# A change to a kernel

A Trainium2 kernel in raw Bass. Each change is traced through the code before it is run; then its result is given, and at the end why.

## The inputs

From the reference program:

~~~python
D_MODEL = 1024
BATCH = 1
SEQ = 256
DEPTH = 2
DEC_BATCH = 8
DEC_SEQ = 4
PAST_LEN = 2048
PAGE_SIZE = 128
MIX_A = D_MODEL // 2
SSM_GROUP = 16
NG_A = MIX_A // SSM_GROUP
SSM_STATE = 64
MIX_B = D_MODEL - MIX_A
HD_B = 64
NH_B = MIX_B // HD_B
CHUNK = 128
MIX_WIDTH = MIX_A + MIX_B
IN_WIDTH = MIX_A + 2 * MIX_B
D_FF = ((8 * D_MODEL // 3 + 63) // 64) * 64
N_EXPERTS = 8
TOP_K = 2
D_FF_EXPERT = D_FF // 2
N_DENSE = (DEPTH + 1) // 2
N_MOE = DEPTH // 2
EPS = 1e-6
DT_MIN = 1e-3
DT_MAX = 1e-1
kernel_name = "hybrid_s5_gmlp_decoder_step"
~~~

The reference program's inputs, by name, type and shape:

~~~text
x_prompt: float32 [1, 256, 1024]
x_sample: float32 [8, 4, 1024]
state_ssm_re: float32 [2, 8, 32, 64]
state_ssm_im: float32 [2, 8, 32, 64]
norm_mix: float32 [2, 1024]
w_in: float32 [2, 1024, 1536]
ssm_a_re: float32 [2, 32, 64]
ssm_a_im: float32 [2, 32, 64]
ssm_log_dt: float32 [2, 32]
ssm_b_re: float32 [2, 32, 64, 16]
ssm_b_im: float32 [2, 32, 64, 16]
ssm_c_re: float32 [2, 32, 16, 64]
ssm_c_im: float32 [2, 32, 16, 64]
ssm_d: float32 [2, 32, 16]
glu_w: float32 [2, 32, 16, 32]
glu_b: float32 [2, 32, 32]
sgu_w: float32 [2, 8, 128, 128]
sgu_b: float32 [2, 8, 128]
sgu_ln_g: float32 [2, 8, 64]
sgu_ln_b: float32 [2, 8, 64]
out_norm_a: float32 [2, 512]
out_norm_b: float32 [2, 512]
w_out: float32 [2, 1024, 1024]
norm_ffn: float32 [2, 1024]
ffn_w_gate: float32 [1, 1024, 2752]
ffn_w_up: float32 [1, 1024, 2752]
ffn_w_down: float32 [1, 2752, 1024]
router_w: float32 [1, 1024, 8]
router_b: float32 [1, 8]
moe_w_gate: float32 [1, 8, 1024, 1376]
moe_w_up: float32 [1, 8, 1024, 1376]
moe_w_down: float32 [1, 8, 1376, 1024]
norm_final: float32 [1024]
~~~

## The kernel

This version passes the check below. Parts that the changes do not touch are left out, as marked.

~~~python
from contextlib import ExitStack
import numpy as np
import concourse.bass as bass
from concourse import mybir
F32 = mybir.dt.float32
F32R = mybir.dt.float32r
I32 = mybir.dt.int32
U32 = mybir.dt.uint32
ALU = mybir.AluOpType
ACT = mybir.ActivationFunctionType
AX = mybir.AxisListType
P = 128
DEPTH = 2
DM = 1024
KT = DM // P
BS, LS = 8, 4
NSAMP = BS * LS
NPROMPT = 256
T = NSAMP + NPROMPT
# ... lines 20 to 32 left out
FT = 11
# ... lines 34 to 55 left out
X_MOE = 32
# ... lines 57 to 69 left out
MPAIRS = 5
DOWN_ORDER = ([(0, range(4)), (1, range(4)), (0, range(4, KT)), (1, range(4, KT))]
# ... lines 72 to 77 stand in the diff
LEAD = KT
PER = 2 * KT + FT
# ... lines 80 to 86 stand in the diff
OUT_BANKS = ((0, 6, 4, 1, 2, 7, 6, 4), (0, 6, 4, 1, 0, 1, 0, 1))
OUT_AFTER = ((0, 0, 0, 0, 0, 0, 2, 3), (0, 0, 0, 0, 1, 4, 5, 6))
WARM_START = 18
SCATTER_BANK = (3, 4, 5, 6, 7, 6, 7, 6)
ADD_AT = (3, 4, 5, 7)
END_DVE, END_POOL = (0, 1, 2, 4, 6), (3, 5, 7)
END_BANK = (3, 4, 5, 0, 1, 2, 6, 7)
assert len(STEPS) == PER and 2 * PER % NSLOT == 0 and NSLOT > LEAD
def by_pool(n):
    return (n + SHIFT) % NSPLIT in POOL_SLOTS
def lows_before(n, pool):
    return sum(by_pool(a) == pool for a in range(n))
# ... lines 99 to 105 stand in the diff
    return sum(moe_by_pool(a) == pool and not (final and small_step(a)) for a in range(n))
# ... lines 107 to 114 stand in the diff
    return P if kk < FT - 1 else FF - P * (FT - 1)
def build(nc, x_d, consts_d, cols_d, misc_d, w_in_d, w_out_d, b_d, c_d, glu_d, ln_d, wst_d, wss_d,
# ... lines 117 to 119 left out
    with ctx:
# ... lines 121 to 130 left out
        G = sb("G", KT * IN_W)
# ... lines 132 to 138 left out
        D = sb("D", FT * DM)
# ... lines 140 to 143 left out
        hbr, = over(("hbr", KT * T, F32R))
        hb = sb("hb", KT * T)
# ... lines 146 to 226 left out
        h_h = Md[:, 2 * FT * T:].rearrange("p (k t) -> p k t", t=T)
# ... lines 228 to 231 left out
        het_h = Me[:, 6144:7552].rearrange("p (k s) -> p k s", k=FT)
        het_l = Me[:, 7552:8960].rearrange("p (k s) -> p k s", k=FT)
        ye_h, ye_l = Me[:, 6144:7168], Me[:, 7552:8576]
        oh = Me[:, 8960:9728].rearrange("p (t s) -> p t s", t=3)
        sgt = Me[:, 9728:10016]
        he = M[:, 10016:11392]
        gslot = M[:, 11392:11393]
        xend = U[:, 0:KT * T].rearrange("p (k t) -> p k t", t=T)
        stage = D[:, 2048:3072].rearrange("p (k s) -> p k s", k=KT)
        pair_x = [hb[:, 0:1024].rearrange("p (k s) -> p k s", k=KT), stage]
        pair_het = M[:, 6144:7552].rearrange("p (k s) -> p k s", k=FT)
        goh = D[:, 3072:3456].rearrange("p (t s) -> p t s", t=3)
        hg_h, hg_l = [[b[:, c:c + 1024].rearrange("p (k s) -> p k s", k=KT) for b in (hbr, hgb)] for c in (0, 1024)]
        def raw_half(n):
            s = n % NSLOT
            where, k = (wraw_g, s) if s < 4 else (wraw_u, s - 4) if s < 8 else (wraw_d, 0)
            return where[:, k * SLOT:k * SLOT + FF]
        def halves(n):
            s = n % NSLOT
            where, k = (wrnd_g, s) if s < 4 else (wrnd_u, s - 4) if s < 8 else (wrnd_d, 0)
            return where[:, k * SLOT + FF:(k + 1) * SLOT], where[:, k * SLOT:k * SLOT + FF]
        def raw_pair(n):
            s = n % NSLOT
# ... lines 255 to 271 left out
        def extent(step):
            return (rows(step[1]), DM) if step[0] == "down" else (P, FF)
        small = G[:, 11008:11168]
# ... lines 275 to 303 left out
        ps = ctx.enter_context(nc.psum_tensor("ps", [P, 8, 512], F32))
# ... lines 305 to 329 left out
        w_in_slot = [sem(f"w_in_slot{j}") for j in range(NSLOT)]
        w_hi = sem("w_hi")
        w_lo_dve = sem("w_lo_dve")
        w_lo_pool = sem("w_lo_pool")
        w_used = sem("w_used")
# ... lines 335 to 346 left out
        xadd = sem("xadd")
# ... lines 348 to 422 left out
        oh_ready = sem("oh_ready")
# ... lines 424 to 426 left out
        gather_mm = sem("gather_mm")
        hgh_ready = sem("hgh_ready")
        hgl_ready = sem("hgl_ready")
        hgbh_ready = sem("hgbh_ready")
        hgbl_ready = sem("hgbl_ready")
        egu_mm = sem("egu_mm")
        esilu_ready = sem("esilu_ready")
        he_ready = sem("he_ready")
        etr_mm = sem("etr_mm")
        heth_ready = sem("heth_ready")
        hetl_ready = sem("hetl_ready")
# ... lines 438 to 447 left out
            eng.wait_ge(lo_pool if pool else lo_dve, lows_before(n, pool) + 1)
        def upto(i, pair, n):
# ... lines 450 to 455 stand in the diff
        def loops(eng):
            return eng.value_load(ni_sb[0:1, 0:1], min_val=1, max_val=1 + MORE)
        block = ctx.enter_context(nc.Block())
        @block.sync
        def _(sp):
# ... lines 461 to 463 left out
            def load_in(l):
# ... lines 465 to 490 left out
                sp.dma_start(D[:, 9216:10240], ln_d[l]).then_inc(mix_in, 16)
# ... lines 492 to 510 left out
            for l in range(DEPTH):
# ... lines 512 to 518 left out
                if l == 0:
                    for n in range(DENSE):
# ... lines 521 to 525 left out
                        kind, a, kh, r, w = dense_chunk(n)
                        f0 = n // HALF_CHUNKS * FF
                        if kind == "down":
                            src = ffn_d_d[0, f0 + a * P:f0 + a * P + r, :]
                            dst = raw_slot(n)[0:r, 0:w]
                        else:
                            f0 += 2 * P * a
                            src = (ffn_g_d if kind == "gate" else ffn_u_d)[0].rearrange("(k p) f -> p k f", p=P)
                            if a < MPAIRS:
                                src = src[:, 4 * kh:4 * kh + 4, f0:f0 + 2 * P]
                                dst = raw_slot(n)[:, 0:w].rearrange("p (k f) -> p k f", k=4)
                            else:
                                src = src[:, :, f0:f0 + rows(FT - 1)]
                                dst = raw_slot(n)[:, 0:w].rearrange("p (k f) -> p k f", k=KT)
                        sp.dma_start(dst, src).then_inc(raw_in[n % NRAW], 16)
                    load_in(1)
            def source(e, row, step):
                kind, k = step
# ... lines 544 to 559 stand in the diff
            sp.wait_ge(y_mm, 4 * DEPTH)
            sp.wait_ge(wo_mm, 8 * DEPTH)
            sp.wait_ge(ids_ready, 1)
            lead = expert_at(slice(0, 1))
            for n in range(NSLOT):
                load_expert_chunk(*lead, n)
# ... lines 566 to 587 stand in the diff
                    sp.dma_start(y_d[:, k, :], h[:, k, :]).then_inc(out_done, 16)
            sp.wait_ge(out_done, 16 * KT)
        @block.gpsimd
        def _(pool):
# ... lines 592 to 596 left out
            def low(n):
                r, w = dense_chunk(n)[3:]
                hi, lo = split_slot(n)
                pool.wait_ge(hi_done, n + 1)
# ... lines 601 to 607 stand in the diff
                                   ALU.subtract).then_inc(w_lo_pool, 1)
# ... lines 609 to 619 left out
            def rotation(l, n, q):
# ... lines 621 to 624 left out
                if n > 1:
                    pool.wait_ge(pw_ready, (len(ROT_STEPS) - 1) * l + ROT_STEPS.index(n))
# ... lines 627 to 636 left out
            for l in range(DEPTH):
# ... lines 638 to 702 left out
                for n in range(DENSE if l == 0 else 0):
# ... lines 704 to 707 left out
                    if n in ROT_AT:
                        rotation(1, ROT_STEPS[ROT_AT.index(n)], sv_ahead)
# ... lines 710 to 714 left out
            pool.memset(tok_h[2 * NSAMP:P, 0, :].bitcast(F32), 0.0).then_inc(tokz_ready, 1)
# ... lines 716 to 728 stand in the diff
                pool.wait_ge(sq_ready, 48 + k + 1)
# ... lines 730 to 736 left out
        def _(act):
            def squares(src, dst, k0, wait):
                for k in range(src.shape[1]):
                    wait(k)
                    act.activation(dst[:, k0 + k, :], src[:, k, :], ACT.Square).then_inc(sq_ready, 1)
            def root(n, b, width, dst):
                act.wait_ge(ms_mm, n + 1)
                act.activation(dst, bank(b), ACT.Sqrt, bias=eps[:, 0:1], scale=1.0 / width).then_inc(sd_ready, 1)
            def high(n):
                r, w = dense_chunk(n)[3:]
                act.wait_ge(raw_in[n % NRAW], 16 * (n // NRAW + 1))
                if n >= NSPLIT:
# ... lines 749 to 755 stand in the diff
                n = (MPAIRS + 1) * hf + p
                nb, r = (2, P) if p < MPAIRS else (1, rows(FT - 1))
# ... lines 758 to 760 left out
            def hidden_high(hf, p):
                n = (MPAIRS + 1) * hf + p
                nb, r = (2, P) if p < MPAIRS else (1, rows(FT - 1))
                buf = (sg, rs)[n % 2][0:r, 0:nb * T].rearrange("p (b t) -> p b t", b=nb)
                act.wait_ge(hid_ready, n + 1)
                act.activation(hid_h[0:r, 2 * p:2 * p + nb, :], buf, ACT.Copy).then_inc(hidh_ready, 1)
# ... lines 767 to 778 left out
            for l in range(DEPTH):
# ... lines 780 to 792 left out
                if l:
                    squares(x, sq0[1], 0, lambda k: act.wait_ge(xadd, X_DENSE[1] + k + 1))
# ... lines 795 to 798 left out
                if l == 0:
                    squares(x, sq0[0], 0, lambda k: act.wait_ge(x_in[k // 4], 16))
                    for k in range(KT):
                        act.activation(h[:, k, :], x[:, k, :], ACT.Copy, scale=col(0, "norm_mix", k)).then_inc(h_ready, 1)
# ... lines 803 to 806 left out
                act.activation(sbias[32:33, :], sb_raw, ACT.Copy).then_inc(bias_high, 1)
                act.wait_ge(rt_mm, l + 1)
                for t, (_, n) in enumerate(TILES):
                    act.activation(r_tok[0:n, t:t + 1], ps[0:n, 7, T + t:T + t + 1], ACT.Copy).then_inc(rt_ready, 1)
# ... lines 811 to 813 left out
                act.activation(CPX[:, 1, :, 0, :], CPX[:, 1, :, 0, :], ACT.Copy, scale=-1.0).then_inc(cn_ready, 1)
                act.wait_ge(ua_ready, 4 * (l + 1))
                for lag in range(CH):
# ... lines 817 to 820 left out
                    if lag == 0:
                        act.wait_ge(vp_mm, l + 1)
                        act.activation(vpart, ps[:, 4, :], ACT.Copy).then_inc(vp_ready, 1)
# ... lines 824 to 828 left out
                for n in range(2 * MT):
                    r, q = divmod(n, MT)
                    act.wait_ge(bt_mm, 8 * l + n + 1)
                    act.activation(BT[:, r, 4 * q:4 * q + 4, :],
                                   ps[:, n % 4, :].rearrange("p (n s) -> p n s", n=4),
                                   ACT.Copy).then_inc(bt_ready, 1)
# ... lines 835 to 853 left out
                for pp in range(4):
                    a, b = 32 * pp, 32 * pp + 32
                    act.activation(Kt[a:b, :, :, a:b], ps[a:b, 0, :].rearrange("p (q s f) -> p q s f", q=MT, s=CH),
                                   ACT.Copy).then_inc(kc_ready, 1)
# ... lines 858 to 873 left out
                for k in range(KT):
                    act.wait_ge(xadd, X_OUT[l] + k + 1)
                    act.activation(sq2[:, k, :], x[:, k, :], ACT.Square).then_inc(sq_ready, 1)
                    if l == 0:
                        act.wait_ge(h_ready, 16 + k + 1)
                        act.activation(h_h[:, k, :], hx[:, k, :], ACT.Copy).then_inc(hh_ready, 1)
# ... lines 880 to 903 left out
            for n in TOK_ORDER:
                src, f = tok_bank(n)
                t, w = n // 2, TILES[n // 2][1]
                act.activation(tok_h[0:w, t, f], src, ACT.Copy, scale=inv[0:w, t:t + 1]).then_inc(tokh_ready, 1)
# ... lines 908 to 911 left out
            for r in range(4):
                act.wait_ge(gather_mm, r + 1)
                both = ps[:, LEAD_BANK[r], :].rearrange("p (k s) -> p k s", s=2 * P)
                act.activation(hg_h[0][:, 2 * r:2 * r + 2, :], both[:, :, 0:P], ACT.Copy)
                act.activation(hg_h[1][:, 2 * r:2 * r + 2, :], both[:, :, P:2 * P], ACT.Copy).then_inc(hgh_ready, 1)
# ... lines 917 to 920 left out
            more = loops(act)
            for n in range(LEAD + ACT_AHEAD - 4, LEAD + ACT_AHEAD):
                moe_high(n)
            def gate_silu(i, a, n0):
                act.wait_ge(w_used, upto(i, 2 * PER, n0))
                for b, (f0, f1) in enumerate(FCH):
                    act.activation(he[:, f0:f1], ps[:, b, 0:f1 - f0], ACT.Silu).then_inc(esilu_ready, 1)
            def hidden_rows(i, a, dst):
                for b in range(3):
                    act.wait_ge(etr_mm, each(i, a, 3, b + 1))
                    m = 4 if b < 2 else 2
                    hh = act.activation(dst[:, 4 * b:4 * b + m, :],
                                        ps[:, 3 + b, 0:m * P].rearrange("p (k s) -> p k s", s=P), ACT.Copy)
                    if b == 2:
# ... lines 935 to 968 stand in the diff
                for b in range(2):
                    act.activation(ye_h[:, 512 * b:512 * b + 512], ps[:, 6 + b, :], ACT.Copy,
                                   scale=gslot).then_inc(yeh_ready, 1)
# ... lines 972 to 981 stand in the diff
            for k in range(1, KT, 2):
                if k in END_DVE:
                    act.wait_ge(h_ready, 40 + END_DVE.index(k) + 1)
                else:
                    act.wait_ge(yend_ready, END_POOL.index(k) + 1)
                act.dma_start(y_d[:, k, :], h[:, k, :]).then_inc(out_done, 16)
        @block.tensor
        def _(pe):
# ... lines 990 to 1006 left out
            for l in range(DEPTH):
# ... lines 1008 to 1020 left out
                if l:
                    pe.wait_ge(xadd, X_DENSE[1] + 8)
# ... lines 1023 to 1083 left out
                for ft in range(MT):
# ... lines 1085 to 1093 left out
                    pair = slice(2 * ft, 2 * ft + 2)
# ... lines 1095 to 1175 left out
                if l == 0:
                    pe.wait_ge(xadd, X_OUT[0] + 5)
                    for hf in range(2):
                        n = HALF_CHUNKS * hf
                        for p in range(MPAIRS + 1):
# ... lines 1181 to 1185 left out
                            for z in range(2):
                                if hf and p < 2:
                                    pe.wait_ge(xadd, X_DENSE[0] + 4 * p + 2 * z + 2)
                                for k0 in range(0, KT, nk):
                                    wait_low(pe, n)
                                    w_hi, w_lo = [w[:, 0:nk * nb * r].rearrange("p (k f) -> p k f", k=nk)
# ... lines 1192 to 1205 left out
                        for kk, ms in DOWN_ORDER:
                            wait_low(pe, n + kk)
                            pe.wait_ge(hidl_ready, (MPAIRS + 1) * hf + kk // 2 + 1)
                            w_hi, w_lo = split_slot(n + kk)
# ... lines 1210 to 1246 left out
            def gather(r, b):
                for k in (2 * r, 2 * r + 1):
                    o = bank(b, 2 * P, (k % 2) * 2 * P)
                    f = slice(k * P, (k + 1) * P)
                    for t in (1, 2):
                        pe.matmul(o, tok_h[:, t, f], oh[:, t, :], start=(t == 1), stop=False)
                        pe.matmul(o, tok_l[:, t, f], oh[:, t, :], start=False, stop=False)
                    mm = pe.matmul(o, tok_h[:, 0, f], oh[:, 0, :], start=False, stop=True)
                mm.then_inc(gather_mm, 1)
            def gate_or_up(n, i, hg, k, b0, final=False):
                wait_halves(pe, n, i, final)
                w_hi, w_lo = halves(n)
                for b, (f0, f1) in enumerate(FCH):
                    o = ps[:, b0 + b, 0:f1 - f0]
                    pe.matmul(o, hg_h[hg][:, k, :], w_hi[:, f0:f1], start=(k == 0), stop=False)
                    pe.matmul(o, hg_h[hg][:, k, :], w_lo[:, f0:f1], start=False, stop=False)
                for b, (f0, f1) in enumerate(FCH):
                    mm = pe.matmul(ps[:, b0 + b, 0:f1 - f0], hg_l[hg][:, k, :], w_hi[:, f0:f1],
                                   start=False, stop=(k == KT - 1))
                    if b0 == 3 and k == KT - 1 and b < 2:
                        mm.then_inc(egu_mm, 1)
                mm.then_inc(w_used, 1)
            def small_gate_or_up(n, i, u, k, b0):
                pe.wait_ge(w_in_slot[n % NSLOT], upto(i, 16 * (2 * PER // NSLOT), slot_bytes(n, True)))
                w = raw_pair(n)
                for b, (f0, f1) in enumerate(FCH):
                    for g in range(2):
                        own = slice(SMALL * g, SMALL * (g + 1))
                        mm = pe.matmul(ps[own, b0 + b, 0:f1 - f0], pair_x[u][:, k, own], w[g][:, f0:f1],
                                       start=(k == 0), stop=(k == KT - 1))
                    if b0 == 3 and k == KT - 1 and b < 2:
                        mm.then_inc(egu_mm, 1)
                mm.then_inc(w_used, 1)
            def small_down(n, i, k):
                pe.wait_ge(w_in_slot[n % NSLOT], upto(i, 16 * (2 * PER // NSLOT), slot_bytes(n, True)))
                w, r = raw_pair(n), rows(k)
                for z in range(2):
                    for g in range(2):
                        own = slice(SMALL * g, SMALL * (g + 1))
# ... lines 1286 to 1297 stand in the diff
                    pe.wait_ge(xadd, each(i, a, 8, X_MOE + k - 1))
                f = slice(k * P, (k + 1) * P)
                b = SCATTER_BANK[k]
                pe.matmul(bank(b), ye_h[:, f], sgt, start=True, stop=False)
                pe.matmul(bank(b), ye_l[:, f], sgt, start=False, stop=True).then_inc(sc_mm, 1)
            pe.wait_ge(oh_ready, 1)
            for r in range(4):
                if r == 2:
                    pe.wait_ge(tokl_ready, 6)
                gather(r, LEAD_BANK[r])
            for k in range(KT):
                if k % 2 == 0:
                    pe.wait_ge(hgl_ready, k // 2 + 1)
                gate_or_up(k, None, 0, k, 0)
            pe.wait_ge(ni_ready, 1)
            more = loops(pe)
            def hidden_transposes(i, a):
                for b in range(3):
                    pe.wait_ge(he_ready, each(i, a, 3, b + 1))
                    for kk in range(4 * b, min(4 * b + 4, FT)):
                        r = rows(kk)
                        mm = pe.transpose(ps[0:r, 3 + b, (kk % 4) * P:(kk % 4 + 1) * P],
                                          he[:, kk * P:kk * P + r], ident)
                    mm.then_inc(etr_mm, 1)
            def gate_transposes(i, a):
                pe.wait_ge(goh_ready, each(i, a, 1, 1))
                for t, (t0, _) in enumerate(TILES):
                    mm = pe.transpose(bank(3, P, t0), goh[:, t, :], ident)
# ... lines 1326 to 1367 stand in the diff
                            if k == 4:
                                pe.wait_ge(oh_ready, i + 2)
# ... lines 1370 to 1405 stand in the diff
                        if m % 4 == 0:
                            pe.wait_ge(yeh_ready, each(i, a, 2, m // 4 + 1))
                        pe.matmul(bank(END_BANK[m]), ye_h[:, m * P:(m + 1) * P], sgt, start=True, stop=False)
                    for m in range(KT):
                        if m % 4 == 0:
                            pe.wait_ge(yel_ready, each(i, a, 2, m // 4 + 1))
                        if m >= 6:
                            pe.matmul(bank(END_BANK[m]), ye_h[:, m * P:(m + 1) * P], sgt, start=True, stop=False)
                        pe.matmul(bank(END_BANK[m]), ye_l[:, m * P:(m + 1) * P], sgt,
                                  start=False, stop=True).then_inc(sc_mm, 1)
# ... lines 1416 to 1425 stand in the diff
            pe.wait_ge(sum_ready, 8)
            pe.matmul(bank(END_BANK[0]), ones, h[:, 3, :], start=False, stop=False)
# ... lines 1428 to 1432 left out
        def _(dve):
# ... lines 1434 to 1440 left out
            def normalise(n, slot, pairs):
# ... lines 1442 to 1444 left out
                for dst, src, gain in pairs:
                    dve.scalar_tensor_tensor(dst, src, gain, r, ALU.mult, ALU.mult).then_inc(h_ready, 1)
            def gained(dst, l, gain, k):
                dve.tensor_scalar(dst, x[:, k, :], col(l, gain, k), None, ALU.mult).then_inc(h_ready, 1)
            def add_to_x(k, b):
                tt(x[:, k, :], x[:, k, :], bank(b), ALU.add).then_inc(xadd, 1)
            def low(n):
                r, w = dense_chunk(n)[3:]
                hi, lo = split_slot(n)
# ... lines 1454 to 1460 stand in the diff
            def hidden_scale(hf, p):
                n = (MPAIRS + 1) * hf + p
                nb, r = (2, P) if p < MPAIRS else (1, rows(FT - 1))
# ... lines 1464 to 1469 left out
            def hidden_dve(hf, p):
# ... lines 1471 to 1474 left out
                up = ps[0:r, b0:b0 + nb, 0:T]
                link(tt(up, up, r_ffn[0:r, :].unsqueeze(1).to_broadcast([r, nb, T]), ALU.mult))
                dve.wait_ge(silu_ready, n + 1)
                tt(buf, buf, up, ALU.mult).then_inc(hid_ready, 1)
# ... lines 1479 to 1811 left out
            def token_low(i):
# ... lines 1813 to 1816 left out
                dst = tok_l[0:w, t, f] if t else tok_h[NSAMP:2 * NSAMP, 0, f]
# ... lines 1818 to 1842 left out
            def pair_one_hots():
# ... lines 1844 to 1848 left out
                last.then_inc(oh_ready, 1)
            def pair_gated_one_hots(u):
                for g in range(2):
                    own, c = slice(SMALL * g, SMALL * (g + 1)), slice(14 + 2 * u + g, 15 + 2 * u + g)
                    for t in range(3):
                        last = dve.tensor_scalar(goh[:, t, own], iota[:, own], pos[:, t, c], gat[:, t, c],
                                                 ALU.is_equal, ALU.mult)
                last.then_inc(goh_ready, 1)
            def gated_one_hots(i):
                for t in range(3):
                    last = dve.tensor_scalar(goh[:, t, :], iota, pos[:, t, bass.ds(i, 1)],
                                             gat[:, t, bass.ds(i, 1)], ALU.is_equal, ALU.mult)
                last.then_inc(goh_ready, 1)
            def output_dve(i, a):
                for b in range(2):
                    f = slice(512 * b, 512 * b + 512)
                    dve.wait_ge(yeh_ready, each(i, a, 2, b + 1))
                    dve.scalar_tensor_tensor(ye_l[:, f], ps[:, 6 + b, :], gslot, ye_h[:, f].bitcast(F32),
                                             ALU.mult, ALU.subtract).then_inc(yel_ready, 1)
            def add_scattered(k, i, a, end=False):
                dve.wait_ge(sc_mm, each(i, a, 8, k + 1))
                dve.wait_ge(xadd, each(i, a, 8, X_MOE - 8 + k + 1))
                add_to_x(k, (END_BANK if end else SCATTER_BANK)[k])
            def lead_low(r):
                both = ps[:, LEAD_BANK[r], :].rearrange("p (k s) -> p k s", s=2 * P)
                k = slice(2 * r, 2 * r + 2)
                dve.wait_ge(hgh_ready, r + 1)
                tt(hg_l[0][:, k, :], both[:, :, 0:P], hg_h[0][:, k, :].bitcast(F32), ALU.subtract).then_inc(hgl_ready, 1)
# ... lines 1877 to 1893 left out
            lead_low(3).then_inc(hgbl_ready, 1)
# ... lines 1895 to 1918 left out
            more = loops(dve)
            def hidden_product(i, a, n0):
                for b, (f0, f1) in enumerate(FCH):
                    dve.wait_ge(esilu_ready, each(i, a, 3, b + 1))
                    if b < 2:
                        dve.wait_ge(egu_mm, each(i, a, 2, b + 1))
                    else:
                        dve.wait_ge(w_used, upto(i, 2 * PER, n0 + KT))
                    tt(he[:, f0:f1], he[:, f0:f1], ps[:, 3 + b, 0:f1 - f0], ALU.mult).then_inc(he_ready, 1)
            def slot_gates(i, a):
                dve.wait_ge(gtr_mm, each(i, a, 1, 1))
                dve.tensor_reduce(gslot, bank(3), AX.X, ALU.add)
# ... lines 1931 to 1952 stand in the diff
                            o = slice(4 * b, 4 * b + m)
                            lo_ = tt(het_l[:, o, :], ps[:, 3 + b, 0:m * P].rearrange("p (k s) -> p k s", s=P),
                                     het_h[:, o, :].bitcast(F32), ALU.subtract)
                            if b == 2:
                                r = rows(FT - 1)
                                lo_ = tt(het_l[0:r, FT - 1, :], ps[0:r, 5, 2 * P:3 * P],
                                         het_h[0:r, FT - 1, :].bitcast(F32), ALU.subtract)
                            lo_.then_inc(hetl_ready, 1)
                    if q == d0 + 2:
                        slot_gates(i, a)
                    if a == 0 and not final and q - d0 in (5, 6, 9, 10):
                        r = (5, 6, 9, 10).index(q - d0)
                        k = slice(2 * r, 2 * r + 2)
                        both = ps[:, (4, 3, 5, 4)[r], :].rearrange("p (k s) -> p k s", s=2 * P)
                        dve.wait_ge(hgh_ready, i * 4 + 4 + r + 1)
                        tt(hg_l[0][:, k, :], both[:, :, 0:P], hg_h[0][:, k, :].bitcast(F32),
# ... lines 1969 to 1995 stand in the diff
            dve.wait_ge(rend_ready, 1)
# ... lines 1997 to 2073 left out
    sp = np.asarray(res["out_sp"]).reshape(DEPTH, 2, NST, 2, NP)
    ss = np.asarray(res["out_ss"]).reshape(DEPTH, 2, NST, 2, NP, BS)
    sp = sp.transpose(3, 0, 4, 1, 2).reshape(2, DEPTH, 1, NG, NST)
# ... lines 2077 to 2081 left out
~~~

## The check

Each version is built for the chip and then run in the instruction-level simulator with its race detector on. The run must end, and the outputs must be finite and agree with the reference within bounds. A version can fail by a data race, a semaphore race, a deadlock, NaN or inf, wrong values, a read of memory that it has not written, or a refusal by the build. The simulator fills memory that was never written with NaN and refuses most reads of bytes that still belong to an earlier tile.

## Change 1, to the kernel above

~~~diff
--- before.py
+++ after.py
@@ -72,6 +72,7 @@
               + [(kk, range(KT)) for kk in range(2, FT)])
 TOK_ORDER = (2, 4, 0, 3, 5, 1)
 LEAD_BANK = (3, 5, 4, 6)
+PAIR_BANK = (6, 7, 0, 1)
 FILL_MASK, FILL_TOK = 11, 6
 NSLOT = 9
 SLOT = 2 * FF
@@ -80,7 +81,8 @@
 STEPS = ([("up", k) for k in range(KT)] + [("gate", 0), ("gate", 1), ("gate", 2)]
          + [("down", k) for k in range(FT)] + [("gate", k) for k in range(3, KT)])
 LAST_STEPS = [s for s in STEPS if s[0] != "gate"]
-SMALL_FROM = LEAD + PER
+UNITS = 4
+TOTAL = LEAD + (UNITS - 1) * PER + len(LAST_STEPS)
 POOL_STEPS = (12, 15, 18, 21, 25)
 ACT_AHEAD, LOW_AHEAD = 5, 4
 GLU_BANKS = ((1, 2), (3, 0), (5, 6), (4, 7))
@@ -99,7 +101,10 @@
 def moe_by_pool(n):
     return n >= LEAD and (n - LEAD) % PER in POOL_STEPS
 def small_step(n):
-    return n >= SMALL_FROM and (n >= SMALL_FROM + PER or STEPS[(n - LEAD) % PER][0] == "gate")
+    if n < LEAD:
+        return False
+    a = min((n - LEAD) // PER, UNITS - 1)
+    return (a + (step_of(n, True)[0] == "gate")) % 2 == 1
 def split_before(n, final=False):
     return sum(not (final and small_step(a)) for a in range(n))
 def moe_lows(n, pool, final=False):
@@ -107,8 +112,12 @@
 def slot_bytes(n, final=False):
     return sum(32 if final and small_step(a) else 16 for a in range(n % NSLOT, n + 1, NSLOT))
 PAIR_LOWS = {p: moe_lows(LEAD + 2 * PER, p) - moe_lows(LEAD, p) for p in (False, True)}
-def step_of(n):
-    return ("gate", n) if n < LEAD else STEPS[(n - LEAD) % PER]
+def step_of(n, final=False):
+    if n < LEAD:
+        return "gate", n
+    if final and n >= LEAD + (UNITS - 1) * PER:
+        return LAST_STEPS[n - LEAD - (UNITS - 1) * PER]
+    return STEPS[(n - LEAD) % PER]
 def bc(ap, n):
     return ap.unsqueeze(2).to_broadcast([ap.shape[0], ap.shape[1], n])
 def rows(kk):
@@ -450,6 +459,8 @@
             return n if i is None else i * pair + n
         def each(i, a, per, n):
             return i * (2 * per) + (per * a + n)
+        def tail_lows(i, a, n):
+            return i * 6 + (3 * (a // 2) + n)
         def wait_halves(eng, n, i=None, final=False):
             pool = moe_by_pool(n)
             eng.wait_ge(w_lo_pool if pool else w_lo_dve, upto(i, PAIR_LOWS[pool], moe_lows(n, pool, final) + 1))
@@ -544,16 +555,17 @@
                 r, w = extent(step)
                 return down_rows[bass.ds(row + k * P, r), :] if kind == "down" else (
                     moe_g_d if kind == "gate" else moe_u_d)[e, k * P:k * P + r, :]
-            def load_expert_chunk(e, row, n, i=None):
-                r, w = extent(step_of(n))
+            def load_expert_chunk(e, row, n, i=None, final=False):
+                r, w = extent(step_of(n, final))
                 if n >= NSLOT:
                     sp.wait_ge(w_used, upto(i, 2 * PER, n - NSLOT + 1))
-                sp.dma_start(raw_half(n)[0:r, 0:w], source(e, row, step_of(n))).then_inc(w_in_slot[n % NSLOT], 16)
-            def load_small_chunks(experts, step, n, i):
-                r, w = extent(step)
+                sp.dma_start(raw_half(n)[0:r, 0:w],
+                             source(e, row, step_of(n, final))).then_inc(w_in_slot[n % NSLOT], 16)
+            def load_small_chunks(experts, n, i):
+                r, w = extent(step_of(n, True))
                 sp.wait_ge(w_used, upto(i, 2 * PER, n - NSLOT + 1))
                 for (e, row), dst in zip(experts, raw_pair(n)):
-                    sp.dma_start(dst[0:r, 0:w], source(e, row, step)).then_inc(w_in_slot[n % NSLOT], 16)
+                    sp.dma_start(dst[0:r, 0:w], source(e, row, step_of(n, True))).then_inc(w_in_slot[n % NSLOT], 16)
             def expert_at(c):
                 e = sp.value_load(ids_sb[0:1, c], min_val=0, max_val=NE - 1)
                 return e, sp.snap(e * FF)
@@ -566,22 +578,19 @@
             sp.wait_ge(ids_ready, 3)
             sp.wait_ge(ni_ready, 1)
             more = loops(sp)
-            def load_pair(i, final):
-                experts = [expert_at(bass.ds(i * 2 + e, 1)) for e in range(2 if final else 3)]
-                for n in range(NSLOT, NSLOT + 2 * PER if not final else LEAD + 2 * PER):
-                    if final and small_step(n):
-                        load_small_chunks(pairs[0], step_of(n), n, i)
-                    else:
-                        load_expert_chunk(*experts[(n - LEAD) // PER + (step_of(n)[0] == "gate")], n, i)
             with sp.Fori(0, more) as i:
-                load_pair(i, False)
+                experts = [expert_at(bass.ds(i * 2 + e, 1)) for e in range(3)]
+                for n in range(NSLOT, NSLOT + 2 * PER):
+                    load_expert_chunk(*experts[(n - LEAD) // PER + (step_of(n)[0] == "gate")], n, i)
+            wide = [expert_at(bass.ds(more * 2 + e, 1)) for e in range(2)]
             pairs = [[expert_at(slice(4 + 2 * u + g, 5 + 2 * u + g)) for g in range(2)] for u in range(2)]
-            load_pair(more, True)
-            n = LEAD + 2 * PER
-            for u, steps in enumerate((STEPS, LAST_STEPS)):
-                for step in steps:
-                    load_small_chunks(pairs[u + (step[0] == "gate")], step, n, more)
-                    n += 1
+            for n in range(NSLOT, TOTAL):
+                a = (n - LEAD) // PER if n < TOTAL - len(LAST_STEPS) else UNITS - 1
+                a += step_of(n, True)[0] == "gate"
+                if a % 2:
+                    load_small_chunks(pairs[a // 2], n, more)
+                else:
+                    load_expert_chunk(*wide[a // 2], n, more, True)
             for k in range(KT):
                 if k % 2 == 0:
                     sp.wait_ge(h_ready, 40 + END_DVE.index(k) + 1)
@@ -601,7 +610,7 @@
                 pool.tensor_tensor(lo[0:r, 0:w], raw_slot(n)[0:r, 0:w], hi[0:r, 0:w].bitcast(F32),
                                    ALU.subtract).then_inc(lo_pool, 1)
             def moe_low(n, i=None, final=False):
-                r, w = extent(step_of(n))
+                r, w = extent(step_of(n, final))
                 hi, lo = halves(n)
                 pool.wait_ge(w_hi, upto(i, 2 * PER, split_before(n, final) + 1))
                 pool.tensor_tensor(lo[0:r, 0:w], raw_half(n)[0:r, 0:w], hi[0:r, 0:w].bitcast(F32),
@@ -716,13 +725,13 @@
             pool.wait_ge(tokz_ready, 1)
             pool.wait_ge(ni_ready, 1)
             more = loops(pool)
-            def pair(i, final):
-                for n in range(LEAD + LOW_AHEAD, LEAD + 2 * PER + (0 if final else LOW_AHEAD)):
-                    if moe_by_pool(n) and not (final and small_step(n)):
-                        moe_low(n, i, final)
             with pool.Fori(0, more) as i:
-                pair(i, False)
-            pair(more, True)
+                for n in range(LEAD + LOW_AHEAD, LEAD + 2 * PER + LOW_AHEAD):
+                    if moe_by_pool(n):
+                        moe_low(n, i)
+            for n in range(LEAD + LOW_AHEAD, TOTAL):
+                if moe_by_pool(n) and not small_step(n):
+                    moe_low(n, more, True)
             for k in range(1, 4):
                 add_blocks(h, k, 5, 48)
             for k in END_POOL:
@@ -749,7 +758,7 @@
                     act.wait_ge(chunk_used, n - NSPLIT + 1)
                 act.activation(split_slot(n)[0][0:r, 0:w], raw_slot(n)[0:r, 0:w], ACT.Copy).then_inc(hi_done, 1)
             def moe_high(n, i=None, final=False):
-                r, w = extent(step_of(n))
+                r, w = extent(step_of(n, final))
                 act.wait_ge(w_in_slot[n % NSLOT], upto(i, 16 * (2 * PER // NSLOT), slot_bytes(n, final)))
                 act.activation(halves(n)[0][0:r, 0:w], raw_half(n)[0:r, 0:w], ACT.Copy).then_inc(w_hi, 1)
             def hidden_act(hf, p):
@@ -935,34 +944,38 @@
                         r = rows(FT - 1)
                         hh = act.activation(dst[0:r, FT - 1, :], ps[0:r, 5, 2 * P:3 * P], ACT.Copy)
                     hh.then_inc(heth_ready, 1)
+            def pair_tokens(i, r):
+                act.wait_ge(gather_mm, i * 4 + 4 + r + 1)
+                both = ps[:, PAIR_BANK[r], :].rearrange("p (k s) -> p k s", s=2 * P)
+                act.activation(pair_x[0][:, 2 * r:2 * r + 2, :], both[:, :, 0:P], ACT.Copy)
+                act.activation(pair_x[1][:, 2 * r:2 * r + 2, :], both[:, :, P:2 * P], ACT.Copy).then_inc(hgh_ready, 1)
             def one(i, a, final):
                 n0 = LEAD + PER * a
-                d0 = STEPS.index(("down", 0))
-                for q in range(PER):
+                small, steps = final and a % 2 == 1, LAST_STEPS if final and a == UNITS - 1 else STEPS
+                d0 = steps.index(("down", 0))
+                for q in range(len(steps)):
                     if q == 0:
                         gate_silu(i, a, n0)
                     if q == KT and a == 1 and not final:
                         act.wait_ge(w_used, upto(i, 2 * PER, n0 + KT))
                         act.activation(hg_h[1], stage, ACT.Copy).then_inc(hgbh_ready, 1)
+                    if final and a == 0 and q - 3 in range(4):
+                        pair_tokens(i, q - 3)
                     if q == d0 - 1:
-                        hidden_rows(i, a, het_h)
-                    if a == 0 and q - d0 in (5, 6, 9, 10):
+                        hidden_rows(i, a, pair_het if small else het_h)
+                    if a == 0 and not final and q - d0 in (5, 6, 9, 10):
                         r = (5, 6, 9, 10).index(q - d0)
                         act.wait_ge(gather_mm, i * 4 + 4 + r + 1)
                         act.activation(stage[:, 2 * r:2 * r + 2, :], gathered(r)[:, :, P:2 * P], ACT.Copy)
-                        act.activation((pair_x[0] if final else hg_h[0])[:, 2 * r:2 * r + 2, :],
+                        act.activation(hg_h[0][:, 2 * r:2 * r + 2, :],
                                        gathered(r)[:, :, 0:P], ACT.Copy).then_inc(hgh_ready, 1)
                     if q == d0 + FT:
                         output_act(i, a, n0 + q)
                     for n in range(n0 + q + ACT_AHEAD - (q == d0 + FT), n0 + q + ACT_AHEAD + (q != d0 + FT - 1)):
-                        if not (final and small_step(n)):
+                        if not (final and (n >= TOTAL or small_step(n))):
                             moe_high(n, i, final)
-            def pair_unit(i, a, last):
-                n0, steps = LEAD + PER * a, LAST_STEPS if last else STEPS
-                d0 = steps.index(("down", 0))
-                gate_silu(i, a, n0)
-                hidden_rows(i, a, pair_het)
-                output_act(i, a, n0 + d0 + FT)
+                if len(steps) == d0 + FT:
+                    output_act(i, a, n0 + len(steps))
             def output_act(i, a, used):
                 act.wait_ge(w_used, upto(i, 2 * PER, used))
                 act.wait_ge(sgt_ready, each(i, a, 1, 1))
@@ -972,10 +985,8 @@
             with act.Fori(0, more) as i:
                 for a in range(2):
                     one(i, a, False)
-            for a in range(2):
+            for a in range(UNITS):
                 one(more, a, True)
-            for a in (2, 3):
-                pair_unit(more, a, a == 3)
             act.activation(warm, eps[:, 0:1], ACT.Sqrt)
             squares(x, h, 0, lambda k: act.wait_ge(xadd, 16 * more + (X_MOE + 24 + k + 1)))
             root(7, END_BANK[0], DM, rs[:, 0:T])
@@ -1286,12 +1297,12 @@
                         mm = pe.matmul(ps[own, 6 + z, :], pair_het[0:r, k, own], w[g][0:r, 512 * z:512 * z + 512],
                                        start=(k == 0), stop=(k == FT - 1))
                 mm.then_inc(w_used, 1)
-            def scatter(k, i, a, gathers, final=False):
+            def scatter(k, i, a, gathers):
                 if k == 0:
                     pe.wait_ge(sgt_ready, each(i, a, 1, 1))
                     pe.wait_ge(yel_ready, each(i, a, 2, 1))
                     if gathers:
-                        pe.wait_ge(hgh_ready if final else hgl_ready, i * 4 + 8)
+                        pe.wait_ge(hgl_ready, i * 4 + 8)
                 elif k == 3:
                     pe.wait_ge(yel_ready, each(i, a, 2, 2))
                 elif k >= 5:
@@ -1326,42 +1337,60 @@
                 mm.then_inc(gtr_mm, 1)
             def one(i, a, final):
                 n0 = LEAD + PER * a
-                gathers = a == 0
-                for q, (kind, k) in enumerate(STEPS):
+                last = final and a == UNITS - 1
+                small, next_small = final and a % 2 == 1, final and a % 2 == 0
+                gathers = a == 0 and not final
+                for q, (kind, k) in enumerate(LAST_STEPS if last else STEPS):
                     if q == 0:
                         pe.wait_ge(xadd, each(i, a, 8, X_MOE - 8 + 3))
-                        if a == 0:
+                        if a == 0 and not final:
                             pe.wait_ge(hgbl_ready, i + 1)
+                    if final and a == 0 and q - 2 in range(4):
+                        if q == 2:
+                            pe.wait_ge(oh_ready, i + 2)
+                            pe.wait_ge(xadd, each(i, a, 8, X_MOE))
+                        elif q == 4:
+                            pe.wait_ge(esilu_ready, each(i, a, 3, 3))
+                        gather(q - 2, PAIR_BANK[q - 2])
                     if kind == "up":
-                        gate_or_up(n0 + q, i, a, k, 3, final)
+                        if small:
+                            small_gate_or_up(n0 + q, i, a // 2, k, 3)
+                        else:
+                            gate_or_up(n0 + q, i, a // 2 if final else a, k, 3, final)
                     elif kind == "gate":
                         if k == 0:
                             pe.wait_ge(esilu_ready, each(i, a, 3, 3))
-                            if a == 1:
+                            if a == (0 if final else 1):
                                 pe.wait_ge(hgh_ready if final else hgl_ready, i * 4 + 8)
-                        if a == 1 and final:
-                            small_gate_or_up(n0 + q, i, 0, k, 0)
+                            if final and a == 1:
+                                pe.wait_ge(hgbl_ready, i + 1)
+                        if next_small:
+                            small_gate_or_up(n0 + q, i, a // 2, k, 0)
                         else:
-                            gate_or_up(n0 + q, i, 1 - a, k, 0, final)
-                    if (kind, k) == ("gate", 1):
+                            gate_or_up(n0 + q, i, 1 if final else 1 - a, k, 0, final)
+                    if (kind, k) == (("up", KT - 1) if last else ("gate", 1)):
                         hidden_transposes(i, a)
                     if kind == "down":
                         if k == 0:
                             pe.wait_ge(xadd, each(i, a, 8, X_MOE))
                         if k % 4 == 0:
-                            pe.wait_ge(hetl_ready, each(i, a, 3, k // 4 + 1))
-                        wait_halves(pe, n0 + q, i, final)
-                        w_hi, w_lo = halves(n0 + q)
-                        r = rows(k)
-                        for z in range(2):
-                            f = slice(512 * z, 512 * z + 512)
-                            pe.matmul(ps[:, 6 + z, :], het_h[0:r, k, :], w_hi[0:r, f], start=(k == 0), stop=False)
-                            pe.matmul(ps[:, 6 + z, :], het_h[0:r, k, :], w_lo[0:r, f], start=False, stop=False)
-                        for z in range(2):
-                            f = slice(512 * z, 512 * z + 512)
-                            mm = pe.matmul(ps[:, 6 + z, :], het_l[0:r, k, :], w_hi[0:r, f], start=False,
-                                           stop=(k == FT - 1))
-                        mm.then_inc(w_used, 1)
+                            pe.wait_ge(heth_ready if small else hetl_ready,
+                                       each(i, a, 3, k // 4 + 1) if small or not final else tail_lows(i, a, k // 4 + 1))
+                        if small:
+                            small_down(n0 + q, i, k)
+                        else:
+                            wait_halves(pe, n0 + q, i, final)
+                            w_hi, w_lo = halves(n0 + q)
+                            r = rows(k)
+                            for z in range(2):
+                                f = slice(512 * z, 512 * z + 512)
+                                pe.matmul(ps[:, 6 + z, :], het_h[0:r, k, :], w_hi[0:r, f], start=(k == 0), stop=False)
+                                pe.matmul(ps[:, 6 + z, :], het_h[0:r, k, :], w_lo[0:r, f], start=False, stop=False)
+                            for z in range(2):
+                                f = slice(512 * z, 512 * z + 512)
+                                mm = pe.matmul(ps[:, 6 + z, :], het_l[0:r, k, :], w_hi[0:r, f], start=False,
+                                               stop=(k == FT - 1))
+                            mm.then_inc(w_used, 1)
                         if k == 1:
                             gate_transposes(i, a)
                         if gathers and k in (4, 5, 8, 9):
@@ -1370,36 +1399,12 @@
                             elif k == 5:
                                 pe.wait_ge(sgt_ready, each(i, a, 1, 1))
                             elif k == 9:
-                                pe.wait_ge(hgh_ready if final else hgl_ready, i * 4 + 5)
+                                pe.wait_ge(hgl_ready, i * 4 + 5)
                             r = (4, 5, 8, 9).index(k)
                             gather(r, (4, 3, 5, 4)[r])
                     if kind == "gate" and k >= 4:
                         for m in (2 * k - 8, 2 * k - 7):
-                            scatter(m, i, a, gathers, final)
-            def pair_unit(i, a, last):
-                n0, u = LEAD + PER * a, a - 2
-                for q, (kind, k) in enumerate(LAST_STEPS if last else STEPS):
-                    if q == 0:
-                        pe.wait_ge(xadd, each(i, a, 8, X_MOE - 8 + 3))
-                    if kind == "up":
-                        small_gate_or_up(n0 + q, i, u, k, 3)
-                    elif kind == "gate":
-                        if k == 0:
-                            pe.wait_ge(esilu_ready, each(i, a, 3, 3))
-                        small_gate_or_up(n0 + q, i, u + 1, k, 0)
-                    if (kind, k) == (("up", KT - 1) if last else ("gate", 1)):
-                        hidden_transposes(i, a)
-                    if kind == "down":
-                        if k == 0:
-                            pe.wait_ge(xadd, each(i, a, 8, X_MOE))
-                        if k % 4 == 0:
-                            pe.wait_ge(heth_ready, each(i, a, 3, k // 4 + 1))
-                        small_down(n0 + q, i, k)
-                        if k == 1:
-                            gate_transposes(i, a)
-                    if kind == "gate" and k >= 4:
-                        for m in (2 * k - 8, 2 * k - 7):
-                            scatter(m, i, a, False)
+                            scatter(m, i, a, gathers)
                 if last:
                     pe.wait_ge(sgt_ready, each(i, a, 1, 1))
                     for m in range(6):
@@ -1416,10 +1421,8 @@
             with pe.Fori(0, more) as i:
                 for a in range(2):
                     one(i, a, False)
-            for a in range(2):
+            for a in range(UNITS):
                 one(more, a, True)
-            for a in (2, 3):
-                pair_unit(more, a, a == 3)
             for k in (4, 5):
                 pe.wait_ge(sq_ready, 48 + k + 1)
                 pe.matmul(bank(END_BANK[0]), ones, h[:, k, :], start=(k == 4), stop=False)
@@ -1454,7 +1457,7 @@
                 dve.wait_ge(hi_done, n + 1)
                 tt(lo[0:r, 0:w], raw_slot(n)[0:r, 0:w], hi[0:r, 0:w].bitcast(F32), ALU.subtract).then_inc(lo_dve, 1)
             def moe_low(n, i=None, final=False):
-                r, w = extent(step_of(n))
+                r, w = extent(step_of(n, final))
                 hi, lo = halves(n)
                 dve.wait_ge(w_hi, upto(i, 2 * PER, split_before(n, final) + 1))
                 tt(lo[0:r, 0:w], raw_half(n)[0:r, 0:w], hi[0:r, 0:w].bitcast(F32), ALU.subtract).then_inc(w_lo_dve, 1)
@@ -1931,22 +1934,27 @@
                 dve.tensor_scalar(sgt, bank(3), 0.0, None, ALU.is_gt).then_inc(sgt_ready, 1)
             def one(i, a, final):
                 n0 = LEAD + PER * a
-                d0 = STEPS.index(("down", 0))
-                for q in range(PER):
-                    if q == 3 and a == 0:
+                small, last = final and a % 2 == 1, final and a == UNITS - 1
+                steps = LAST_STEPS if last else STEPS
+                d0 = steps.index(("down", 0))
+                for q in range(len(steps)):
+                    if a == 0 and q == (0 if final else 3):
                         dve.wait_ge(gather_mm, i * 4 + 4)
                         if final:
                             pair_one_hots()
                         else:
                             one_hots(i * 2 + 2)
                     if q == 5:
-                        gated_one_hots(i * 2 + a)
+                        if small:
+                            pair_gated_one_hots(a // 2)
+                        else:
+                            gated_one_hots(i * 2 + (a // 2 if final else a))
                     if q == KT:
                         hidden_product(i, a, n0)
                     if q == KT + 1 and a == 1 and not final:
                         dve.wait_ge(hgbh_ready, i + 1)
                         tt(hg_l[1], stage, hg_h[1].bitcast(F32), ALU.subtract).then_inc(hgbl_ready, 1)
-                    if q == d0 - 1:
+                    if q == d0 - 1 and not small:
                         for b in range(3):
                             dve.wait_ge(heth_ready, each(i, a, 3, b + 1))
                             m = 4 if b < 2 else 2
@@ -1969,27 +1977,22 @@
                            ALU.subtract).then_inc(hgl_ready, 1)
                     if q == d0 + FT:
                         output_dve(i, a)
-                    if STEPS[q][0] == "gate" and STEPS[q][1] in ADD_AT:
-                        j = 2 * ADD_AT.index(STEPS[q][1])
+                    if steps[q][0] == "gate" and steps[q][1] in ADD_AT:
+                        j = 2 * ADD_AT.index(steps[q][1])
                         for m in (j, j + 1):
                             add_scattered(m, i, a)
                     n = n0 + q + LOW_AHEAD
-                    if not moe_by_pool(n) and not (final and small_step(n)):
+                    if not moe_by_pool(n) and not (final and (n >= TOTAL or small_step(n))):
                         moe_low(n, i, final)
-            def pair_unit(i, a, last):
-                pair_gated_one_hots(a - 2)
-                hidden_product(i, a, LEAD + PER * a)
-                slot_gates(i, a)
-                output_dve(i, a)
-                for m in range(KT):
-                    add_scattered(m, i, a, last)
+                if last:
+                    output_dve(i, a)
+                    for m in range(KT):
+                        add_scattered(m, i, a, True)
             with dve.Fori(0, more) as i:
                 for a in range(2):
                     one(i, a, False)
-            for a in range(2):
+            for a in range(UNITS):
                 one(more, a, True)
-            for a in (2, 3):
-                pair_unit(more, a, a == 3)
             dve.wait_ge(xadd, 16 * more + (X_MOE + 32))
             dve.wait_ge(sd_ready, 8)
             dve.reciprocal(rs[:, 0:T], rs[:, 0:T]).then_inc(rend_ready, 1)
~~~

### Trace

1. The diff, in order:
 - `PAIR_BANK = (6, 7, 0, 1)` names PSUM banks for new gathers.
 - `UNITS`, `TOTAL`, `small_step` and `step_of(n, final)` renumber the tail as four units: wide, small, wide, small.
 - `tail_lows` is a new count for `hetl_ready`.
 - SP: the tail loads become one loop over `wide` and `pairs`, on `w_used` and `w_in_slot`.
 - Pool: the tail lows run to `TOTAL`.
 - ACT: `pair_tokens` writes `pair_x[0]` and `pair_x[1]` in unit 0 at q = 3..6. `pair_unit` merges into `one`.
 - PE: the gathers move to unit 0, q = 2..5. Operands are chosen by parity and `a // 2`.
 - DVE: `pair_one_hots` moves to q = 0, and `pair_unit` merges into `one`.

2. Numbering. `STEPS` has 8 up, 3 gate, 11 down and 5 gate, so PER = 27. `LAST_STEPS` has 19, and TOTAL = 8 + 81 + 19 = 108. Units start at n = 8, 35, 62 and 89. Small chunks are 16-18, 30-42, 46-56, 70-72 and 84-107. SP at n = 43 has a = 1, plus 1 for the gate, giving 2 and `wide[1]`. At n = 70 it gets a = 3 and `pairs[1]`. At n = 89..107 it gets a = 3. These agree with `small_step`.

3. Is an index past the last step reached? At DVE q = 18 of the last unit, n = 89 + 18 + 4 = 111. The guard `n >= TOTAL` is tested before `small_step`. ACT has the same guard, and Pool stops at 107. Closed.

4. Slot counts. The loop adds 54 / 9 = 6 chunks of 16 to each slot, which matches `16 * (2 * PER // NSLOT)`. For n = 16 (slot 7), `slot_bytes(16, True)` is 16 + 32 = 48, and SP issues one DMA for chunk 7 and two for chunk 16. For n = 43 the same slot has chunks 7, 16, 25, 34 and 43: 16 + 32 + 16 + 32 + 16 = 112. SP issues exactly those. The full total is awaited, as the Trainium skill (DMA: Bandwidth & Descriptors) requires of DMA completion. Reuse of a slot waits on `w_used` at n - 8, after PE has read it.

5. Counts for highs and lows. ACT walks n upward from 13 and skips small chunks. In a full unit, q = 21 gives an empty range and q = 22 gives two, so no chunk is missed. `split_before(n, True)` counts the same set. Chunks 8..12 are ups of unit 0, wide in both numberings, so the split work carried out of the loop remains valid.

6. The gathers' PSUM. PE at q = 2 waits `oh_ready` i + 2 and all earlier adds, `each(i, 0, 8, X_MOE)`, before it writes banks 6 and 7. Before bank 0 it waits `esilu_ready`, third count, so `gate_silu` has finished banks 0..2. Gate 0 waits `hgh_ready` i * 4 + 8, so ACT has emptied all four banks before gate writes 0..2 and before down writes 6 and 7. The PSUM side holds.

7. `oh` and `stage`. DVE waits `gather_mm` i * 4 + 4 before it rewrites `oh`. The earlier DVE read of `stage`, for `hg_l[1]`, stands before `pair_one_hots` on the strictly ordered DVE queue. Its completion reaches ACT through `oh_ready`, PE's gather and `gather_mm`. So the new write of `pair_x[1]`, which is `stage`, comes after that read.

8. `pair_x[0]`. What else occupies `hb[:, 0:1024]`? The printed lines are `hbr, = over(("hbr", KT * T, F32R))` followed at once by `hb = sb("hb", KT * T)`: equal sizes, one F32R and one F32. The body of `over` is left out. The name and the pairing indicate one storage under two dtypes, as with `pair_het = M[:, 6144:7552]` beside `het_h = Me[:, 6144:7552]`. The old tail also chose `pair_x[0] if final else hg_h[0]` at the same places, after unit 0's ups.
 Expanding the nested list gives `hg_h = [hbr[:, 0:1024], hgb[:, 0:1024]]`. On that reading `pair_x[0]` and `hg_h[0]` are the same 1024 columns with the same k blocks.

9. Unit 0 by hand. PE `gate_or_up(n0 + q, i, a // 2, k, 3, final)` has index 0, so it reads `hg_h[0][:, k, :]` for k = 0..7 at q = 0..7.
 - r = 0: PE gathers at q = 2, after ups 0 and 1. ACT writes blocks 0 and 1. Both were read earlier, and matmuls complete in order, so `gather_mm` covers them.
 - r = 1: PE gathers at q = 3, after ups 0, 1 and 2, and then issues up 3. ACT writes blocks 2 and 3. Block 3 is still to be read.
 - r = 2: ups 0..3 precede it. ACT writes blocks 4 and 5, both still to be read.
 - r = 3: ups 0..4 precede it. ACT writes blocks 6 and 7, both still to be read.

10. Does another wait hold ACT until up 3 is complete? `pair_tokens(i, 1)` waits only `gather_mm` i * 4 + 6. Up 3 is n = 11, so its completion is `w_used` at base + 12. The last `moe_high` before it is n = 15, whose load waited `w_used` only at base + 7. `gate_silu` waited base + 8. Chunks 16..18 are small and skipped, so no later high brings a wait. ACT is therefore held to at most base + 8 plus the gather. Up 3's matmuls stand after that gather on PE, and nothing makes ACT wait for them.

11. Does PE wait the other way, for ACT's copy, before up 3? `wait_halves` waits a low of chunk 11, already produced. The wait on `hgh_ready` stands at gate 0, q = 8. The read of block 3 and the write of block 3 are thus unordered. The old placement, at downs 4, 5, 8 and 9, had all eight ups ahead of every gather on PE; the move removed that protection.

12. Remaining places. `tail_lows` gives i * 6 + n for unit 0 and i * 6 + 3 + n for unit 2, matching three `hetl_ready` increments per wide unit. `hg[1]` in unit 1's gate is covered by `hgbl_ready` i + 1. `pair_gated_one_hots(a // 2)` gives 0 and 1. The last unit has d0 = 8, so DVE runs the product at q = 8 and `slot_gates` at q = 10, and `output_dve` follows the loop. No wait cycle appears.

13. Weighing. Counts, slots and banks close. The token overwrite does not: ACT's copy into `pair_x[0]` blocks 3 to 7 meets PE's reads of `hg_h[0]` with no ordering. It rests on `over` placing `hbr` on `hb`, which the declarations strongly suggest but do not print. Wrong tokens could follow as well, but the detector should report the unordered pair first. The forecast is a data race in SBUF.

Verdict before the run: it fails with a data race (chance of passing: 17 in 100).

### Result

The version read memory that it had not written, or went out of bounds.

~~~text
RuntimeError: Attempt to read data for sbuf tensor hbr (id: 26) accessed memory that's potentially conflicting with
  - hb (line 131, 
~~~

## Trying a fix

Steps 9 to 11 found this fault. The message names `hbr`, which PE reads as `hg_h[0]`, against `hb`, which ACT writes as `pair_x[0]`; its access ranges are cut. The copies need a wait on `w_used` for unit 0's eight ups.

~~~diff
--- before.py
+++ after.py
@@ -946,4 +946,5 @@
                     hh.then_inc(heth_ready, 1)
             def pair_tokens(i, r):
+                act.wait_ge(w_used, upto(i, 2 * PER, LEAD + KT))
                 act.wait_ge(gather_mm, i * 4 + 4 + r + 1)
                 both = ps[:, PAIR_BANK[r], :].rearrange("p (k s) -> p k s", s=2 * P)
~~~

The count base + 16 is reached only after chunk 15, the last up, so every read of `hg_h[0]` precedes the copies. The new risk is a wait cycle: ACT issued the high of 15 at q = 2, DVE makes its low at q = 3, and PE waits for `hgh_ready` only at gate 0, so none appears. Banks 6, 7, 0 and 1 keep the gathers until then. A second, hidden fault in the renumbered tail remains the main doubt. Chance of passing: 79 in 100.

The patched version passed the check.

The run confirms that the wait closes the refused read and brings no deadlock; it was not run on a chip. The patch cures the fault but adds more order than needed. The copies of r write blocks 2r and 2r + 1 of `pair_x[0]`, whose last read as `hg_h[0]` is up 2r + 1, so by the printed order base + 2r + 10 would do in `pair_tokens`, and only r = 3 needs all eight ups. On the printed lines the copy into `pair_x[1]` needs none of it, since no up of unit 0 reads `stage`. Neither looser form was run, and the body of `over` is left out: the message shows that `hbr` and `hb` conflict, but which columns coincide is inferred from the declarations. The patch keeps the early gathers but gives up the overlap of their copies with the ups.

## Why change 1 failed

The deciding rule, that the simulator refuses most reads of bytes that still belong to an earlier tile, comes from the check's text, and the message shows it applied here. In the passing kernel the gathers stood behind all eight ups on PE, and `gather_mm` carried that order to ACT. A chip could be harmed: the code lets the new tokens replace ones still needed, which would give wrong products whenever the copy lands first (not run).

The trace in hindsight. Steps 8 to 11 reached the cause, and their counts stand on recount.

Step 13 went wrong in the class: "the detector should report the unordered pair first." It assumed, without testing, that the race report precedes the ownership check. The check's own text says the simulator "refuses most reads of bytes that still belong to an earlier tile", and step 8 had already found two tensor names on what it took for one storage.

Step 9 stopped at "still to be read" and never asked what the simulator does when the copy lands first. Gather r = 3 precedes up 5, whereas block 7 is read by up 7, with ups 5 and 6 between. Nothing keeps the copy from finishing in that gap, so a refused read was a concrete outcome to weigh against the race.

To carry over. When a change moves a producer earlier and its destination shares bytes with a differently named tensor, list every later read under the other name; if the write can land first, this simulator may refuse the read before any race is reported.
